# A change to a kernel

A Trainium2 kernel in raw Bass. Each change is traced through the code before it is run; then its result is given, and at the end why.

## The inputs

From the reference program:

~~~python
D_MODEL = 1024
BATCH = 1
SEQ = 256
DEPTH = 2
N_MIXERS = 3
BLOCK = 128
NORM_EPS = 1e-6
SB_HEADS = 16
SB_HEAD_DIM = 64
SB_WIDTH = SB_HEADS * SB_HEAD_DIM
MLA_HEADS = 8
MLA_NOPE_DIM = 128
MLA_ROPE_DIM = 64
MLA_QK_DIM = MLA_NOPE_DIM + MLA_ROPE_DIM
MLA_V_DIM = 128
MLA_Q_RANK = 256
MLA_KV_RANK = 128
MLA_WIDTH = MLA_HEADS * MLA_V_DIM
ROPE_THETA = 10000.0
SWA_HEADS = 16
SWA_KV_HEADS = 4
SWA_GROUP = SWA_HEADS // SWA_KV_HEADS
SWA_HEAD_DIM = 64
SWA_WINDOW = 128
SWA_WIDTH = SWA_HEADS * SWA_HEAD_DIM
DEPTH_2 = 1
GRID_W = 64
CTX_LEN = 256
N_MOD = 6
EPS = 1e-6
NEG_INF = -1e30
D_MIX = D_MODEL
NA_HEAD_DIM = 64
D_NA = D_MIX // 2
NA_HEADS = D_NA // NA_HEAD_DIM
NA_WIN_H = 8
NA_WIN_W = 16
RPB_H = 2 * NA_WIN_H - 1
RPB_W = 2 * NA_WIN_W - 1
D_HY = D_MIX // 4
HY_ORDER = 2
HY_SHORT = 3
HY_EMB = 33
HY_FILT = 64
HY_FAST_DECAY = 0.3
HY_SLOW_DECAY = 1.5
HY_TARGET = 1e-2
D_CF = D_MIX - D_NA - D_HY
CF_KERNEL = 31
D_IN = 3 * D_NA + (HY_ORDER + 1) * D_HY + 2 * D_CF
def setup_inputs(seed=0):
    out = dict(first_inputs(seed))
    for name, value in second_inputs(seed + 1).items():
        if name != "x":
            out[name + "_2"] = value
    return out
def setup_inputs(seed=0):
    import zlib
    import numpy as np
    out = dict(_drawn_inputs(seed))
    spreads = {}
    factors = {'l0_norm': 4.179,
     'l1_norm': 8.0,
     'l1_q_a_norm': 8.0,
     'l1_kv_a_norm': 8.0,
     'l1_q_head_norm': 8.0,
     'l1_k_head_norm': 8.0,
     'ctx_2': 2.844,
     'b_mod_2': 4.706,
     'norm1_g_2': 8.0,
     'norm2_g_2': 28.059,
     'na_rpb_2': 64.0,
     'hy_short_b_2': 21.529,
     'hy_filt_b1_2': 8.0,
     'hy_filt_freq_2': 8.0,
     'hy_filt_b2_2': 8.0,
     'cf_dw_b_2': 64.0,
     'cf_ln_g_2': 200.0,
     'cf_ln_b_2': 200.0,
     'final_norm_g_2': 25.26,
     'cf_dw_w_2': 3.109}
    for name, (base, spread) in spreads.items():
        noise = np.random.default_rng([zlib.crc32(name.encode()), seed]).standard_normal(out[name].shape)
        drawn = base * np.exp(spread * noise) if base else spread * noise
        out[name] = jnp.asarray(drawn.astype(out[name].dtype))
    for name, factor in factors.items():
        out[name] = (out[name] * factor).astype(out[name].dtype)
    return out
~~~

## The kernel

This version passes the check below. Parts that the changes do not touch are left out, as marked.

~~~python
import math
from contextlib import ExitStack
import numpy as np
import concourse.bass as bass
from concourse import mybir
F32 = mybir.dt.float32
F32R = mybir.dt.float32r
ALU = mybir.AluOpType
ACT = mybir.ActivationFunctionType
AX = mybir.AxisListType
T = 256
D = 1024
NEG = -1e30
NSLOT = 6
SLOT = 4096
TWO_PI = 2.0 * math.pi
MAGIC = 1.5 * 2.0 ** 23
COLS = {}
def _cols_layout():
    at = 0
    for name, n in [("l0_norm", 8), ("l1_norm", 8), ("q_a", 2), ("kv_a", 1), ("gq", 1), ("gk", 1),
                    ("b_mod", 48), ("norm1", 8), ("norm2", 8), ("final", 8), ("c", 16),
                    ("sw", 18), ("sb", 6), ("bd", 4), ("cw", 62), ("cb", 2), ("lng", 2), ("lnb", 2), ("four", 16)]:
        COLS[name] = (at, n)
        at += n
    return at
NCOL = _cols_layout()
CONST = {}
KEPT = {"n32": (0, 32), "ident": (32, 128), "iota": (160, 32)}
# ... lines 30 to 37 stand in the diff
    return at
NCONST = _const_layout()
def build_program(nc, ins, outs):
    with ExitStack() as ctx:
        _program(nc, ins, outs, ctx)
SEMS = """
ld_x0 ld_x1 ld_x2 ld_x3 ones ld_pc ld_cc ld_hf ld_row ld_ctx ld_crow ld_w0 ld_w1 ld_w2
w0_hi w0_lo w_hi w_lo proj
rms_sq rms_s1 rms_cp rms_s2 rms_rt rms_rc rms_o x_hi x_lo sp_hi sp_lo res
# ... lines 47 to 53 stand in the diff
ml_s ml_mx ml_e ml_r ml_p ml_t ml_tc ml_o ml_u
pad mix nqk nv hc_d cf_d cf_p cf_a cf_m
na_s na_mx na_e na_p na_t na_tc na_o na_u
hy_t hy_tc hy_f hy_m hy_mp hy_i hy_g
rt_p rt_d rt_w rt_a rt_tr rt_h rt_hc rt_top rt_sl rt_gm rt_x rt_xa rt_xd
me_pc me_h1 me_h2 me_h3 me_h4 me_gx me_gt me_sg me_y0 me_y1 me_sp me_sc
out
""".split()
NB = 4
NMOE = NSLOT + 6
def _pairs():
    out = [("l0_w_in", 0, 256), ("l0_w_in", 256, 256)]
    out += [("l0_w_in", a, 512) for a in (512, 1024, 1536, 3072, 3584, 2048, 2560)]
    out += [("l0_w_out", a, 512) for a in (0, 512)]
    out += [("l1_w_in", 0, 448), ("l1_w_in", 448, 512), ("l1_w_in", 960, 512)]
    out += [("l1_w_out", a, 512) for a in (0, 512)]
    out += [("w_in_2", 512, 512), ("w_in_2", 2048, 512), ("w_in_2", 2560, 256)]
    out += [("w_in_2", 1024, 512), ("w_in_2", 1536, 512), ("w_in_2", 0, 512)]
    out += [("w_out_2", a, 512) for a in (0, 512)]
    return out
PAIRS = _pairs()
FIRSTC = [0]
for _p in PAIRS:
    FIRSTC.append(FIRSTC[-1] + _p[2])
FIRST = [0]
for _p in PAIRS:
    FIRST.append(FIRST[-1] + (_p[2] + 255) // 256)
def _chunks():
# ... lines 82 to 158 left out
def _program(nc, I, O, ctx):
# ... lines 160 to 170 left out
        return (nc.sbuf_base + 31) // 32 * 32
    def pair(name, at):
        return nc.alloc_sbuf_tensor_at(name, [128, 2 * SLOT], F32, offset=at)
    pair_at = [base() + 8 * SLOT * i for i in range(3)]
    ring = [sb(f"ring{i}", SLOT, rounded=True) for i in range(NSLOT)]
    pair_at.append(base())
    late1 = sb("late1", 2 * SLOT, rounded=True)
    pair_at.append(base())
    A = sb("late0", SLOT, rounded=True)
    few_at = base()
    few = sb("few", SLOT, rounded=True)
    pair_at.append(base())
    hT = sb("hT", 8 * T, rounded=True)
    S = sb("S", 8 * T, rounded=True)
    G = sb("G", 8 * T, rounded=True)
    U = sb("U", 8 * T, rounded=True)
    pairs = [pair(f"pair{i}", at) for i, at in enumerate(pair_at)]
    xT = sb("xT", 8 * T)
    V = sb("V", 8 * T)
    R = sb("R", 11 * T, rounded=True)
    BB = late1[:, 0:8 * T]
    SPEC = late1[:, 8 * T:18 * T]
    CC = late1[:, 18 * T:18 * T + NCONST]
    CX = few[:, 0:8 * T]
    SR = few[:, 8 * T:12 * T]
    r_cx = few[:, 12 * T:13 * T]
    rowg = few[:, 13 * T:13 * T + 128]
# ... lines 198 to 203 stand in the diff
    sm = sb("sm", 216)
    rw = sb("rw", 256)
    bank = [ctx.enter_context(nc.psum_tensor(f"ps{i}", [128, 512], F32)) for i in range(8)]
    def c_(name, a=None, b=None):
        t, (at, n) = (KC, KEPT[name]) if name in KEPT else (CC, CONST[name])
        return t[:, at + (a or 0):at + (n if b is None else b)]
    def p_(name, i=0, n=1):
        at, _ = COLS[name]
        return PC[:, at + i:at + i + n]
    def v3(t, c, w=T, at=0):
        return t[:, at:at + c * w].rearrange("p (c t) -> p c t", c=c)
    def r_(ap):
        return bass.AP(twins[ap.tensor.name], ap.offset, ap.ap)
    def two(b):
        return bank[b][:, :].rearrange("p (c t) -> p c t", c=2)
    mm = lambda e, o, l, r, st, sp_=True, sk=False: e.matmul(o, l, r, start=st, stop=sp_, skip_group_check=sk)
    xc = lambda c: xT[:, c * T:(c + 1) * T]
    hc = lambda c: hT[:, c * T:(c + 1) * T]
    uc = lambda c: U[:, c * T:(c + 1) * T]
    ac = lambda c: A[:, c * T:(c + 1) * T]
    ah = lambda c: A[:, (8 + c) * T:(9 + c) * T]
    rc = lambda c: R[:, c * T:(c + 1) * T]
    gc = lambda c: G[:, c * T:(c + 1) * T]
    sc = lambda c: S[:, c * T:(c + 1) * T]
    vc = lambda c: V[:, c * T:(c + 1) * T]
    bc = lambda c: BB[:, c * T:(c + 1) * T]
    cxc = lambda c: CX[:, c * T:(c + 1) * T]
    def piece_src(use):
# ... lines 232 to 241 left out
        return I["l1_w_ukv"].unsqueeze(1), 1, 2048
# ... lines 243 to 252 left out
    def conv_hi(e, k):
# ... lines 254 to 258 left out
        e.activation(r_(h[:, :, c["a"]:c["z"]]), w[:, :, c["a"]:c["z"]], ACT.Copy).then_inc(s["w_hi"], 1)
    def conv_lo(e, k):
# ... lines 261 to 263 left out
        e.tensor_tensor(r_(w), w, r_(h), ALU.subtract).then_inc(s["w_lo"], 1)
    w0h = lambda u, i: view((u, 0))[:, 2 * i:2 * i + 2, :]
    def conv_hi0(e, i):
# ... lines 267 to 270 left out
        e.activation(r_(w0h("H", i)), w0h("W", i), ACT.Copy).then_inc(s["w0_hi"], 1)
    def conv_lo0(e, i):
        e.wait_ge(s["w0_hi"], i + 1)
        e.tensor_tensor(r_(w0h("W", i)), w0h("W", i), r_(w0h("H", i)), ALU.subtract).then_inc(s["w0_lo"], 1)
    def pe_idle(e, n, b=5):
        for _ in range(n):
            mm(e, bank[b][:, 256:384], c_("ident"), c_("ident"), True, True, True)
    def pe_idle0(e, n):
        e.wait_ge(s["pad"], 1)
        for _ in range(n):
            mm(e, bank[3][:, :], identb, b16[:, :], True, True, True)
# ... lines 282 to 333 left out
    def pe_rms_sum(e, nu, scr):
# ... lines 335 to 337 left out
        elif nu >= 2:
            e.wait_ge(s["rms_rt"], ROOTS[nu - 1])
        for c in range(8):
            e.wait_ge(s["rms_sq"], 8 * nu + c + 1)
            i = mm(e, b[32 * (c % 4):32 * (c % 4) + 32, 0:T], c_("n32"), scr(c), c < 4, c >= 4, True)
        i.then_inc(s["rms_s1"], 1)
    def pe_rms_sum4(e, cs):
        if cs[0] == 0:
            e.wait_ge(s["rms_rt"], ROOTS[3])
        for c in cs:
            e.wait_ge(s["rms_sq"], 32 + c + 1)
            i = mm(e, bank[4][32 * (c % 4):32 * (c % 4) + 32, 0:T], c_("n32"), vc(c), c < 4, c >= 2, True)
        if cs[-1] == 5:
            i.then_inc(s["rms_s1"], 1)
    def pe_rms_col(e):
# ... lines 353 to 355 left out
        for t in range(2):
            mm(e, b[:, t:t + 1], nrow(4)[:, t * 128:(t + 1) * 128], c_("n32", 0, 1), t == 0, True, True)
# ... lines 358 to 362 left out
    def pe_rms_all(e, nu):
        b = rms_bank(nu)
        e.wait_ge(s["rms_cp"], nu + 1)
        if nu in (0, 2):
            for t in range(2):
                mm(e, b[:, t:t + 1], nrow(nu)[:, t * 128:(t + 1) * 128], c_("n32", 0, 1), True, True, True)
        mm(e, b[:, T:2 * T], c_("nones"), nrow(nu), True, True, True).then_inc(s["rms_s2"], 1)
# ... lines 370 to 397 left out
    def row2(nu):
        return nrow(nu).unsqueeze(1).broadcast_to([128, 2, T])
    def dve_rms_out(e, nu, c, src, scale, out):
        e.scalar_tensor_tensor(out(c), src(c), scale(c), nrow(nu), ALU.mult, ALU.mult).then_inc(s["rms_o"], 1)
    def act_x_hi(e, c, g, hi):
        e.activation(r_(hi(c)), xc(c), ACT.Copy, scale=g(c)).then_inc(s["x_hi"], 1)
    def dve_x_lo(e, sg, c, g, hi, out):
        e.wait_ge(s["x_hi"], 8 * sg + c + 1)
        e.scalar_tensor_tensor(r_(out(c)), xc(c), g(c), r_(hi(c)), ALU.mult, ALU.subtract).then_inc(s["x_lo"], 1)
# ... lines 407 to 409 left out
    def dve_h_lo(e, sg, c, hi, out, bias):
        e.wait_ge(s["x_hi"], 8 * sg + c + 1)
        e.scalar_tensor_tensor(r_(out(c)), out(c), bias(c), r_(hi(c)), ALU.add, ALU.subtract).then_inc(s["x_lo"], 1)
    def x_ready(sg):
        return "x_lo", lambda c: 8 * sg + c + 1
    def act_split_u(e, n, c, hi):
        e.activation(r_(hi(c)), uc(c), ACT.Copy).then_inc(s["sp_hi"], 1)
    def dve_split_u(e, n, c, hi):
        e.wait_ge(s["sp_hi"], n + 1)
        e.tensor_tensor(r_(uc(c)), uc(c), r_(hi(c)), ALU.subtract).then_inc(s["sp_lo"], 1)
# ... lines 420 to 445 left out
    def pe_mod_tr(e):
        e.wait_ge(s["mod_a"], 1)
        for j in range(4):
            k = e.transpose(bank[5][:, j * 128:(j + 1) * 128], mtmp[:, j * 128:(j + 1) * 128], c_("ident"))
        k.then_inc(s["mod_t"], 1)
    def act_mod(e):
        e.wait_ge(s["mod_p"], 4)
        e.activation(mtmp, bank[5][:, :], ACT.Copy).then_inc(s["mod_a"], 1)
# ... lines 454 to 502 left out
    def pe_filters(e, step):
# ... lines 504 to 506 left out
        elif step == 2:
            e.wait_ge(s["hf_a"], 1)
            mm(e, bank[7][0:64, 0:T], w2, hf_h, True).then_inc(s["hf_p"], 1)
        elif step in (4, 5):
# ... lines 511 to 515 left out
        elif step >= 6:
# ... lines 517 to 526 left out
    def dve_filters(e, step):
        if step in (1, 3):
# ... lines 529 to 534 left out
            e.tensor_scalar(hf_k, hf_k, MAGIC, None, ALU.subtract).then_inc(s["hf_d"], 1)
# ... lines 536 to 542 left out
        elif step in (4, 5):
            t = step - 4
            o2 = lambda a: a.rearrange("p (o c) -> p o c", o=2)
            dcf = BB[:, t * 512:t * 512 + 256].unsqueeze(1).broadcast_to([128, 2, 256])
            dcb = BB[:, t * 512 + 256:t * 512 + 512].unsqueeze(1).broadcast_to([128, 2, 256])
# ... lines 548 to 553 left out
            e.tensor_tensor(diff[:, t, :], summ[:, t, :], hf_tmp, ALU.subtract).then_inc(s["hf_d"], 1)
            e.wait_ge(s["hf_d"], 17 + 4 * t)
            e.tensor_tensor(summ[:, t, :], summ[:, t, :], hf_tmp, ALU.add).then_inc(s["hf_d"], 1)
    def act_filters(e, step):
# ... lines 558 to 562 left out
        elif step >= 6:
            d = step - 6
            e.wait_ge(s["hf_p"], 7 + d)
            e.activation(HF[d][0], bank[6 + d % 2][:, :], ACT.Copy).then_inc(s["hf_a"], 1)
# ... lines 567 to 569 left out
    def dve_gate_r(e, nu, g, j):
        e.wait_ge(s["proj"], g + 1)
        e.tensor_tensor(v3(G, 8)[:, 2 * j:2 * j + 2, :], two(pb(g)), row2(nu), ALU.mult).then_inc(s["gate_r"], 1)
    def act_gate(e, n, j, tmp):
        e.wait_ge(s["gate_r"], n + 1)
        e.activation(tmp, G[:, 512 * j:512 * j + 512], ACT.Tanh, scale=0.5).then_inc(s["gate_t"], 1)
    def dve_gate(e, n, j, tmp):
        o = G[:, 512 * j:512 * j + 512]
        e.wait_ge(s["gate_t"], n + 1)
        e.scalar_tensor_tensor(o, tmp, 1.0, o, ALU.add, ALU.mult).then_inc(s["gate"], 1)
    gt0 = lambda j: U[:, 512 * j:512 * j + 512]
    gt1 = lambda j: BB[:, 512 + 512 * (j % 2):1024 + 512 * (j % 2)]
    def dve_residual(e, g, c, scale=None):
        e.wait_ge(s["proj"], g + 1)
        for n in range(2):
            o = bank[pb(g)][:, n * T:(n + 1) * T]
            if scale is None:
                e.tensor_tensor(xc(c + n), o, xc(c + n), ALU.add).then_inc(s["res"], 1)
            else:
                e.scalar_tensor_tensor(xc(c + n), o, scale(c + n), xc(c + n), ALU.mult, ALU.add).then_inc(s["res"], 1)
    sb_e1 = lambda h: R[:, (h % 4) * 384:(h % 4 + 1) * 384] if h >= 4 else (S, U)[h // 2][:, (h % 2 + 2) * 384:(h % 2 + 3) * 384]
    def sb_L(h):
        if h < 4:
            return (S, U)[h // 2][:, (h % 2) * 384:(h % 2 + 1) * 384]
        return hT[:, (h % 6) * 384:(h % 6 + 1) * 384] if h % 6 < 5 else R[:, 1536:1920]
    sb_w = lambda h: S[:, (h % 4) * 384:(h % 4 + 1) * 384]
    sb_b = lambda h: bank[(4, 5, 7, 0, 1, 2)[h % 6]]
    def pe_sb_z(e, i):
# ... lines 598 to 607 stand in the diff
        k_ = {h: A[64 * (h % 2):64 * (h % 2) + 64, (8 + h // 2) * T:(9 + h // 2) * T] for h in hs}
# ... lines 609 to 651 stand in the diff
        if i:
            e.wait_ge(s["sb_u"], i)
        else:
            e.wait_ge(s["l0_v"], 4)
        for h in hs:
            mm(e, bank[6][64 * (h % 2):64 * (h % 2) + 64, 0:256], V[:, h * 64:h * 64 + 64], sb_w(h)[:, 0:256], True, True, True)
        for h in hs:
            k = mm(e, bank[6][64 * (h % 2):64 * (h % 2) + 64, 128:256], V[:, 1024 + h * 64:1088 + h * 64], sb_w(h)[:, 256:384], False, True, True)
        k.then_inc(s["sb_o"], 1)
    def dve_sb_o(e, i):
        e.wait_ge(s["sb_o"], i + 1)
        e.wait_ge(s["gate"], i // 2 + 1)
        e.scalar_tensor_tensor(uc(i), bank[6][:, 0:256], 0.5, gc(i), ALU.mult, ALU.mult).then_inc(s["sb_u"], 1)
    lat = [S[:, 0:448], S[:, 448:896]]
    lat_sq = [S[:, 1024:1472], S[:, 1536:1984]]
    latT = v3(R, 3)
    qnT, knT = v3(A, 8), v3(A, 8, T, at=8 * T)
    qrT, krT = v3(hT, 4), v3(hT, 4, T, at=4 * T)
    qt = [S[:, 0:1536], U[:, 0:1536]]
    qrp = [S[:, 1536:2048], U[:, 1536:2048]]
    ktk = [S[:, 0:1024], U[:, 0:1024]]
    krb = [R[:, 5 * T:5 * T + 512], R[:, 7 * T:7 * T + 512]]
    sqb = krb
    ssq, ssk, scq, rk = sm[:, 64:80], sm[:, 80:96], sm[:, 96:112], sm[:, 112:128]
    pe_rope = R[:, 3 * T:3 * T + 128]
    t1 = R[:, 4 * T:4 * T + 64]
    cosd = lambda t: c_("cosd", 64 * t, 64 * t + 64)
    sind = lambda t: c_("sind", 64 * t, 64 * t + 64)
# ... lines 680 to 704 left out
    def pe_lat_tr(e):
        for t in range(2):
            e.wait_ge(s["st_d"], 2 * t + 5)
            for j in range(3):
                b, o = (6, j * T) if j < 2 else (7, 0)
                k = e.transpose(bank[b][:, o + t * 128:o + t * 128 + 128], lat[t][:, j * 128:(j + 1) * 128], c_("ident"))
        k.then_inc(s["lt_p"], 1)
    def act_lat_tr(e):
        e.wait_ge(s["lt_p"], 1)
        for j in range(3):
            b, o = (6, j * T) if j < 2 else (7, 0)
            g = p_("q_a", j) if j < 2 else p_("kv_a")
            e.activation(latT[:, j, :], bank[b][:, o:o + T], ACT.Copy, scale=g).then_inc(s["lt_a"], 1)
    def dve_kpe_rope(e):
        for t in range(2):
# ... lines 720 to 725 left out
            e.tensor_tensor(o, x_, cosd(t), ALU.mult).then_inc(s["pr_d"], 1)
            e.tensor_tensor(t1[:, 0:32], x_[:, 32:64], sind(t)[:, 0:32], ALU.mult).then_inc(s["pr_d"], 1)
            e.tensor_tensor(t1[:, 32:64], x_[:, 0:32], sind(t)[:, 32:64], ALU.mult).then_inc(s["pr_d"], 1)
# ... lines 729 to 740 left out
    def act_uq(e, n):
# ... lines 742 to 746 left out
        e.activation(qt[t][:, g * 384:(g + 1) * 384], b[:, 0:384], ACT.Copy).then_inc(s["uq_sq"], 1)
# ... lines 748 to 755 left out
    def dve_q_rope(e, t):
# ... lines 757 to 759 left out
        rg = rowg[:, 0:64].unsqueeze(1).broadcast_to([128, 8, 64])
        cb_ = cosd(t).unsqueeze(1).broadcast_to([128, 8, 64])
        sb_ = lambda a, b: sind(t)[:, a:b].unsqueeze(1).broadcast_to([128, 8, 32])
# ... lines 763 to 784 left out
    def pe_q_tr(e):
        for hp in range(4):
# ... lines 787 to 789 left out
            for n in range(4):
                h, t = 2 * hp + n // 2, n % 2
                k = e.transpose(bank[TURN[(8 + hp) % 3]][:, n * 128:(n + 1) * 128], qt[t][:, h * 192:h * 192 + 128], c_("ident"))
            k.then_inc(s["tr_p"], 1)
    def act_q_tr(e):
        for hp in range(4):
            e.wait_ge(s["tr_p"], hp + 1)
            e.activation(A[:, 2 * hp * T:(2 * hp + 2) * T], bank[TURN[(8 + hp) % 3]][:, :], ACT.Copy, scale=p_("gq")).then_inc(s["tr_a"], 1)
    def pe_qr_tr(e):
        for t in range(2):
            e.wait_ge(s["qr_d"], 5 * t + 5)
            wait_turn(e, 12 + t)
            for n in range(4):
                k = e.transpose(bank[TURN[(12 + t) % 3]][:, n * 128:(n + 1) * 128], qrp[t][:, n * 128:(n + 1) * 128], c_("ident"))
# ... lines 804 to 817 left out
    def act_ukv(e, n):
# ... lines 819 to 823 left out
        e.activation(ktk[t][:, g * 256:(g + 1) * 256].rearrange("p (h d) -> p h d", h=2), bb[:, :, 0:128], ACT.Copy).then_inc(s["uk_sq"], 1)
# ... lines 825 to 835 left out
    def dve_rk(e):
# ... lines 837 to 844 left out
        for t in range(2):
            pr = pe_rope[:, 64 * t:64 * t + 64].unsqueeze(1).broadcast_to([128, 8, 64])
            rb = rk[:, 8 * t:8 * t + 8].unsqueeze(2).broadcast_to([128, 8, 64])
            e.tensor_tensor(krb[t].rearrange("p (h d) -> p h d", h=8), pr, rb, ALU.mult).then_inc(s["kt_d"], 1)
        for t in range(2):
            kt3 = ktk[t].rearrange("p (h d) -> p h d", h=8)
            rb = rk[:, 8 * t:8 * t + 8].unsqueeze(2).broadcast_to([128, 8, 128])
# ... lines 852 to 857 left out
    def pe_k_tr(e):
        e.wait_ge(s["gate_r"], 6)
        pe_idle(e, 0, 3)
        for t in range(2):
            e.wait_ge(s["kt_d"], t + 1)
            wait_turn(e, 22 + t)
            for n in range(4):
                k = e.transpose(bank[TURN[(22 + t) % 3]][:, n * 128:(n + 1) * 128], krb[t][:, n * 128:(n + 1) * 128], c_("ident"))
# ... lines 866 to 868 left out
        for hp in range(4):
# ... lines 870 to 872 left out
            for n in range(4):
                h, t = 2 * hp + n // 2, n % 2
                k = e.transpose(bank[TURN[(24 + hp) % 3]][:, n * 128:(n + 1) * 128], ktk[t][:, h * 128:h * 128 + 128], c_("ident"))
            k.then_inc(s["tr_p"], 1)
    def act_k_tr(e):
        for t in range(2):
            e.wait_ge(s["tr_p"], 7 + t)
            e.activation(krT[:, :, t * 128:(t + 1) * 128], bank[TURN[(22 + t) % 3]][:, :].rearrange("p (c t) -> p c t", c=4), ACT.Copy).then_inc(s["tr_a"], 1)
        for hp in range(4):
            e.wait_ge(s["tr_p"], 9 + hp)
            e.activation(A[:, (8 + 2 * hp) * T:(10 + 2 * hp) * T], bank[TURN[(24 + hp) % 3]][:, :], ACT.Copy, scale=p_("gk")).then_inc(s["tr_a"], 1)
# ... lines 884 to 887 left out
    def pe_ml_s(e, h):
        b = bank[h % 3]
        p0 = 64 * (h % 2)
        q, k_ = qnT[:, h, :], knT[:, h, :]
        qr = hT[p0:p0 + 64, (h // 2) * T:(h // 2 + 1) * T]
        kr = hT[p0:p0 + 64, (4 + h // 2) * T:(5 + h // 2) * T]
        if h == 0:
            e.wait_ge(s["tr_d"], 2)
            e.wait_ge(s["b16"], 2)
            e.wait_ge(s["gate"], 8)
# ... lines 898 to 900 left out
        mm(e, b[:, 0:128], q[:, 0:128], k_[:, 0:128], True, True, True)
        mm(e, b[:, 128:384], q[:, 128:256], k_[:, 0:256], False, True, True)
        mm(e, b[:, 0:128], identb, causb, False, True, True)
        mm(e, b[:, 256:384], identb, causb, False, True, True)
# ... lines 905 to 917 left out
    def act_ml_exp(e, h):
# ... lines 919 to 923 left out
        for t in range(2):
            a, z = RNG[t]
            e.activation(ml_pb(h)[:, a:z], bank[h % 3][:, a:z], ACT.Exp, bias=s8(h, 2 + t),
# ... lines 927 to 934 left out
    def pe_ml_t(e, h):
# ... lines 936 to 939 left out
        for j in range(3):
            k = e.transpose(b[:, j * 128:(j + 1) * 128], p[:, j * 128:(j + 1) * 128], c_("ident"))
        k.then_inc(s["ml_t"], 1)
    def act_ml_t(e, h):
# ... lines 944 to 946 left out
        e.activation(ml_pt(h), bank[(3, 4)[h % 2]][:, 0:384], ACT.Copy).then_inc(s["ml_tc"], 1)
# ... lines 948 to 965 left out
    def act_mix(e, i):
        g = (34, 35, 36, 41, 42)[i]
        e.wait_ge(s["proj"], g + 1)
        if i == 1:
            e.activation(CF[:, :, 15:271], two(pb(g)), ACT.Copy).then_inc(s["mix"], 1)
        elif i == 2:
            e.activation(tg, two(pb(g)), ACT.Tanh, scale=0.5).then_inc(s["mix"], 1)
        else:
            c = (4, 0, 0, 0, 2)[i]
            e.activation(HU[:, c:c + 2, 1:257], two(pb(g)), ACT.Copy).then_inc(s["mix"], 1)
# ... lines 976 to 1006 left out
    def act_nqk(e, i):
        g, c = ((30, 8), (31, 10), (32, 4), (33, 6), (43, 0), (44, 2))[i]
        e.wait_ge(s["proj"], g + 1)
        e.activation(qkT[:, c:c + 2, :], two(pb(g) if i < 5 else 5), ACT.Copy, scale=0.125 if i >= 4 else 1.0).then_inc(s["nqk"], 1)
    def act_nv(e, i):
# ... lines 1012 to 1014 left out
        e.activation(V[:, t * 512:(t + 1) * 512], bank[pb(g)][:, :], ACT.Copy).then_inc(s["nv"], 1)
# ... lines 1016 to 1020 left out
    def pe_hy_t(e, n):
# ... lines 1022 to 1026 left out
        for c in range(2):
            for t in range(2):
                o = bank[6][:, t * 256 + c * 128:t * 256 + c * 128 + 128]
                k = e.transpose(o, hy_z[:, c, t * 128:(t + 1) * 128], c_("ident"))
        k.then_inc(s["hy_t"], 1)
    def act_hy_t(e, n):
        e.wait_ge(s["hy_t"], n + 1)
        e.activation(hy_Z, two(6), ACT.Copy).then_inc(s["hy_tc"], 1)
# ... lines 1035 to 1055 left out
    def pool_hy_mul(e, n):
        e.wait_ge(s["hy_m"], 5 * n + 2)
        e.tensor_tensor(hy_Y[:, 0:2, :], hy_Y[:, 0:2, :], hy_tmp, ALU.subtract).then_inc(s["hy_mp"], 1)
# ... lines 1059 to 1075 left out
    def pe_cf_mean(e):
        e.wait_ge(s["cf_d"], 64)
        for c in range(2):
            k = mm(e, bank[7][:, 0:T], c_("nones"), cy[:, c, :], c == 0, c == 1)
# ... lines 1080 to 1087 left out
    def pe_cf_var(e):
        e.wait_ge(s["cf_a"], 1)
        e.wait_ge(s["hy_m"], 5)
        for c in range(2):
            k = mm(e, bank[6][:, 0:T], c_("nones"), cf8[:, c, :], c == 0, c == 1)
# ... lines 1093 to 1127 left out
    def pe_na_s(e, i):
# ... lines 1129 to 1143 left out
        for u, h in us.items():
            k = mm(e, na_b(u)[:, 0:256], c_("ident"), na_bias(h)[:, t * 256:(t + 1) * 256], False, True, True)
# ... lines 1146 to 1152 left out
    def act_na_exp(e, i):
        for u in (2 * i, 2 * i + 1):
# ... lines 1155 to 1157 left out
            e.activation(na_pb(u), na_b(u)[:, :], ACT.Exp, bias=s4(u, 1), accum_out=s4(u, 2)).then_inc(s["na_e"], 1)
# ... lines 1159 to 1164 left out
    def pe_na_t(e, i):
        for u in (2 * i, 2 * i + 1):
# ... lines 1167 to 1170 left out
            for j in range(4):
                k = e.transpose(b[:, j * 128:(j + 1) * 128], na_pb(u)[:, j * 128:(j + 1) * 128], c_("ident"))
            k.then_inc(s["na_t"], 1)
    def act_na_t(e, i):
        for u in (2 * i, 2 * i + 1):
# ... lines 1176 to 1178 left out
            e.activation(na_pt(u), bank[3 + u % 2][:, :], ACT.Copy).then_inc(s["na_tc"], 1)
# ... lines 1180 to 1203 left out
    io = c_("iota").unsqueeze(1).broadcast_to([128, 2, 32])
# ... lines 1205 to 1211 left out
    def dve_router_w(e):
        e.wait_ge(s["ld_row"], 32)
        e.wait_ge(s["mod_d"], 32)
        e.tensor_tensor(rw_t, rw3, sh2.broadcast_to([128, 8, 32]), ALU.mult).then_inc(s["rt_w"], 1)
        e.wait_ge(s["gain"], 3)
        e.tensor_tensor(rw3, rw3, gs[:, 16:24].unsqueeze(2).broadcast_to([128, 8, 32]), ALU.mult).then_inc(s["rt_w"], 1)
        e.wait_ge(s["rt_w"], 1)
        e.tensor_reduce(rw_s, rw_t.rearrange("p c e -> p e c"), AX.X, ALU.add).then_inc(s["rt_w"], 1)
    def pe_router_b(e):
        e.wait_ge(s["rt_w"], 3)
        e.wait_ge(s["hy_g"], 8)
        mm(e, bank[6][:, 0:32], c_("nones"), rw_s, True).then_inc(s["rt_p"], 1)
# ... lines 1224 to 1240 left out
    def dve_softmax(e):
# ... lines 1242 to 1248 left out
        e.tensor_tensor(a3, a3, mx[:, 0:2].unsqueeze(2).broadcast_to([128, 2, 16]), ALU.subtract).then_inc(s["rt_d"], 1)
# ... lines 1250 to 1254 left out
        e.tensor_tensor(a3, a3, mx[:, 2:4].unsqueeze(2).broadcast_to([128, 2, 16]), ALU.mult).then_inc(s["rt_d"], 1)
    def act_softmax(e):
        e.wait_ge(s["rt_d"], 5)
        e.activation(aff, aff, ACT.Exp).then_inc(s["rt_a"], 1)
    def pe_aff_tr(e):
        e.wait_ge(s["rt_d"], 8)
        for t in range(2):
            k = e.transpose(bank[1][0:16, t * 128:(t + 1) * 128], a3[:, t, :], c_("ident"))
        k.then_inc(s["rt_tr"], 1)
    def pe_tokens(e, ns):
        for n in ns:
# ... lines 1266 to 1268 left out
            for c in range(c0, c0 + 4):
                e.wait_ge(s["res"], 16 + c + 1)
                k = e.transpose(bank[2 + n % 2][:, (c - c0) * 128:(c - c0 + 1) * 128], xc(c)[:, t * 128:(t + 1) * 128], c_("ident"))
            k.then_inc(s["rt_h"], 1)
    def act_tokens(e):
        for n in range(4):
# ... lines 1275 to 1278 left out
            e.activation(V[:, t * 1024 + c0 * 128:t * 1024 + c0 * 128 + 512], bank[2 + n % 2][:, :], ACT.Copy,
# ... lines 1280 to 1295 left out
    def pe_slot_tr(e):
        e.wait_ge(s["rt_top"], 11)
        for t in range(2):
            k = e.transpose(bank[5][:, t * 16:(t + 1) * 16], slot[:, t * 128:(t + 1) * 128], c_("ident")[0:16, 0:16])
        k.then_inc(s["rt_sl"], 1)
    def dve_onehot(e, ex):
# ... lines 1302 to 1310 left out
        at = at.rearrange("p (t e) -> p t e", t=2)[:, :, ex:ex + 1].broadcast_to([128, 2, 32])
# ... lines 1312 to 1349 left out
    def dve_gather(e, ex):
# ... lines 1351 to 1353 left out
        e.tensor_tensor(x3, bank[6][:, 0:256].rearrange("p (c j) -> p c j", c=8),
                        gs[:, 16:24].unsqueeze(2).broadcast_to([128, 8, 32]), ALU.mult).then_inc(s["rt_xd"], 1)
        e.wait_ge(s["rt_xd"], 2 * ex + 1)
        e.tensor_tensor(x3, x3, sh2.broadcast_to([128, 8, 32]), ALU.add).then_inc(s["rt_xd"], 1)
    ysb, hs, ht, sg = R[:, 0:1024], R[:, 1024:1536], R[:, 1536:2048], R[:, 2048:2304]
# ... lines 1359 to 1387 left out
    def sp_expert(e, q):
        if q < 2:
            e.wait_ge(s["proj"], LAST[21])
        elif q == 2:
            e.wait_ge(s["hy_m"], 10)
            e.wait_ge(s["na_s"], 4)
        elif q == 3:
            e.wait_ge(s["na_s"], 8)
            e.wait_ge(s["cf_m"], 12)
        elif q == 4:
            e.wait_ge(s["hy_g"], 8)
            e.wait_ge(s["rt_p"], 1)
        elif q == 6:
            e.wait_ge(s["na_o"], 8)
        elif q == 7:
            e.wait_ge(s["proj"], LAST[22])
        elif q == 9:
            e.wait_ge(s["proj"], LAST[23])
        elif q in (12, 13):
            e.wait_ge(s["me_pc"], q - 11)
        elif q >= 188:
# ... lines 1409 to 1433 left out
    def act_expert_h(e, ex):
# ... lines 1435 to 1437 left out
        e.activation(hs, bank[2 * (ex % 2)][:, :], ACT.Tanh, scale=0.5).then_inc(s["me_h1"], 1)
    def dve_expert_h(e, ex):
        h = hs
# ... lines 1441 to 1477 left out
    def pe_expert_t(e, ex):
# ... lines 1479 to 1481 left out
        for t in range(2):
            k = e.transpose(bank[7][:, t * 128:(t + 1) * 128], gx[:, t * 128:(t + 1) * 128], c_("ident"))
        k.then_inc(s["me_gt"], 1)
    def act_expert_t(e, ex):
# ... lines 1486 to 1488 left out
        e.activation(sg, bank[7][:, 0:256], ACT.Copy).then_inc(s["me_sg"], 1)
    def pool_expert(e, ex):
# ... lines 1491 to 1493 left out
        for t in range(2):
            src = gm(ex)[:, t, :].unsqueeze(1).broadcast_to([128, 4, 32])
# ... lines 1496 to 1530 left out
    def act_expert_y(e, ex, j):
        o, y = y_part(e, ex, j)
        e.activation(o, y, ACT.Copy).then_inc(s["me_y0"], 1)
# ... lines 1534 to 1550 left out
    def act_out_root(e):
# ... lines 1552 to 1554 left out
        e.activation(rn, rn, ACT.Exp, scale=-0.5).then_inc(s["rms_rc"], 1)
# ... lines 1556 to 1561 left out
    def dve_out(e, i):
# ... lines 1563 to 1566 left out
        e.tensor_tensor(o, o, rn.unsqueeze(1).broadcast_to([128, 2, T]), ALU.mult).then_inc(s["rms_o"], 1)
# ... lines 1568 to 1570 left out
    def sp_program(e):
# ... lines 1572 to 1581 left out
        e.dma_start(SR[:, :], I["crow"].broadcast_to([128, 1024])).then_inc(s["ld_crow"], 16)
# ... lines 1583 to 1592 left out
        for u in loads[4:]:
            issue(u)
            if u == ("W", 12):
                e.dma_start(rowg[:, :], I["rowg"].broadcast_to([128, 128])).then_inc(s["ld_row"], 16)
# ... lines 1597 to 1609 left out
    def pe_program(e):
        X0 = dict(hi=rc, lo=hc)
        X1 = dict(hi=ah, lo=hc)
        XM = dict(hi=ac, lo=uc)
# ... lines 1614 to 1623 left out
        pe_filters(e, 0)
        pe_proj(e, 2, **X0)
        pe_proj(e, 3, **X0)
        pe_proj(e, 4, **X0)
        pe_filters(e, 2)
        pe_proj(e, 5, **X0)
        pe_rms_sum(e, 1, gc)
        pe_proj(e, 6, **X0)
        pe_rms_all(e, 1)
        pe_proj(e, 7, **X0)
        pe_filters(e, 4)
        pe_proj(e, 8, **X0)
        pe_filters(e, 5)
        pe_proj(e, 9, **X0)
        pe_filters(e, 6)
        pe_filters(e, 7)
        pe_proj(e, 10, **X0)
        pe_filters(e, 8)
        pe_proj(e, 11, **X0)
        pe_filters(e, 9)
        pe_tok(e, 12, **X0)
        pe_filters(e, 10)
        pe_sb_z(e, 0)
        pe_tok(e, 13, **X0)
        pe_sb_z(e, 1)
        pe_tok(e, 14, **X0)
        pe_tok(e, 15, **X0)
        for i in range(11):
# ... lines 1652 to 1658 stand in the diff
                pe_sb_z(e, i)
            if 0 <= i - 3 < 8:
                pe_sb_o(e, i - 3)
            if i == 9:
                pe_proj(e, 16, cs=(2, 3, 4), first=False, last=False, **XB)
        pe_proj(e, 16, cs=(5, 6), first=False, last=False, **XB)
        pe_proj(e, 16, cs=(7,), first=False, **XB)
        for g in range(17, 20):
            pe_proj(e, g, **XM)
        e.wait_ge(s["res"], 4)
        pe_tok(e, 20, ready=x_ready(1), **X1)
        pe_rms_sum(e, 2, sc)
        pe_tok(e, 21, **X1)
        pe_rms_all(e, 2)
        pe_proj(e, 22, **X1)
        pe_lat_tr(e)
        pe_proj(e, 23, **X1)
        pe_uq(e)
        pe_proj(e, 24, **X1)
        pe_proj(e, 25, **X1)
        pe_q_tr(e)
        pe_mod(e, 0)
        pe_qr_tr(e)
        pe_mod(e, 1)
        pe_ukv(e)
        pe_mod(e, 2)
        pe_mod(e, 3)
# ... lines 1686 to 1803 left out
    def act_program(e):
# ... lines 1805 to 1817 left out
                act_x_hi(e, c, lambda c: p_("l0_norm", c), rc)
        conv(2)
        for c in range(8):
            act_rms_sq(e, 0, c, xc, vc)
        conv(4)
        act_crow(e)
        act_cvec(e)
        act_rms_root(e, 0)
        conv(6)
        act_filters(e, 1)
        e.wait_ge(s["row_d"], 1)
        e.wait_ge(s["ld_ctx"], 16)
        conv(8)
        for c in range(8):
            act_rms_sq(e, 1, c, cxc, gc)
        act_filters(e, 3)
        conv(10)
        act_rms_root(e, 1)
        conv(12)
        e.wait_ge(s["hf_d"], 22)
        act_gate(e, 0, 0, gt0(0))
        act_gate(e, 1, 1, gt0(1))
        conv(14)
        act_filters(e, 6)
        act_filters(e, 7)
        act_gate(e, 2, 2, gt0(2))
        act_filters(e, 8)
# ... lines 1845 to 1850 stand in the diff
            p, t = 5 + i // 2, i % 2
            e.wait_ge(s["proj"], g + 1)
            if i == 0:
                wait_col(e, 0)
            e.activation(V[:, t * 1024 + (p - 5) * 512:t * 1024 + (p - 5) * 512 + 512], bank[pb(g)][:, :], ACT.Copy,
                         scale=r_col(0, t, 1)).then_inc(s["l0_v"], 1)
        def act_sb_u(e, c):
            e.wait_ge(s["sb_u"], c + 1)
            act_split_u(e, c, c, ac)
        ev_v(0)
        e.preload_act_table_set("natural_log_exp_and_others")
        act_sb_z(e, 0)
        act_sb_z(e, 1)
        ev_v(1)
        act_sb_z(e, 2)
        conv(18)
        act_sb_z(e, 3)
        ev_v(2)
        ev_v(3)
        for i in range(11):
            if 0 <= i - 2 < 8:
                act_sb_c(e, 2 * i - 4)
                if i == 9:
                    act_sb_u(e, 3)
                    act_sb_u(e, 4)
                act_sb_c(e, 2 * i - 3)
            if i == 7:
                act_sb_u(e, 0)
                act_sb_u(e, 1)
            if i == 8:
                act_sb_u(e, 2)
            if 2 <= i < 8:
                act_sb_z(e, 2 * i)
                act_sb_z(e, 2 * i + 1)
        for c in (5, 6, 7):
            act_sb_u(e, c)
        conv(20)
        for g in range(16, 20):
            if g == 18:
                conv(22)
            for c in (2 * g - 32, 2 * g - 31):
                e.wait_ge(s["res"], c + 1)
                act_x_hi(e, c, lambda c: p_("l1_norm", c), ah)
            for c in (2 * g - 32, 2 * g - 31):
# ... lines 1895 to 1902 stand in the diff
            e.activation(lat[t], bank[(20 + t) % NB][:, 0:448], ACT.Copy, scale=r_col(2, t, 1)).then_inc(s["lat"], 1)
        act_lat_stats(e)
        act_lat_tr(e)
        conv(26)
        act_gate(e, 4, 0, gt1(0))
        act_gate(e, 5, 1, gt1(1))
        for n in range(8):
            act_uq(e, n)
        act_scq(e)
        act_q_tr(e)
        e.wait_ge(s["gate"], 6)
        act_gate(e, 6, 2, gt1(0))
        act_gate(e, 7, 3, gt1(1))
        for n in range(8):
            act_ukv(e, n)
        act_rk(e)
        act_mod(e)
        act_k_tr(e)
        for i in range(11):
            if i >= 5:
                e.wait_ge(s["ml_u"], i - 4)
                act_split_u(e, 8 + i - 5, i - 5, ac)
            if i == 7:
                act_ml_t(e, 5)
            if i < 8:
                act_ml_exp(e, i)
            if 0 <= i - 2 < 8 and i != 7:
# ... lines 1930 to 1932 left out
        for c in (6, 7):
            e.wait_ge(s["ml_u"], c + 1)
            act_split_u(e, 8 + c, c, ac)
        conv(30)
        e.wait_ge(s["mod_t"], 1)
        e.wait_ge(s["gate"], 8)
# ... lines 1939 to 2020 left out
    def dve_program(e):
# ... lines 2022 to 2052 left out
        ev_qk(4)
        dve_filters(e, 3)
        dve_rms_copy(e, 1)
        dve_mod(e, 4, 3)
        ev_qk(5)
        conv(10)
        ev_qk(6)
        dve_rms_inv(e, 1)
        ev_qk(7)
        dve_filters(e, 4)
        conv(12)
        for j in range(4):
            dve_gate_r(e, 0, 8 + j, j)
            if j == 0:
                dve_filters(e, 5)
            dve_mod(e, 5, j)
            if j:
                dve_gate(e, j - 1, j - 1, gt0(j - 1))
            if j == 2:
                conv(14)
        dve_gate(e, 3, 3, gt0(3))
        conv(16)
        dve_mod(e, 6, 0)
        dve_mod(e, 6, 1)
        wait_filters(e)
        dve_sb_z(e, 0)
        dve_sb_z(e, 1)
        dve_mod(e, 6, 2)
# ... lines 2081 to 2099 stand in the diff
                dve_split_u(e, 0, 0, ac)
                dve_split_u(e, 1, 1, ac)
            if i >= 9:
                dve_split_u(e, i - 4, i - 4, ac)
        dve_split_u(e, 7, 7, ac)
        conv(20)
        for g in range(16, 20):
            dve_residual(e, g, 2 * (g - 16))
            if g == 17:
                dve_mod(e, 7, 0)
                dve_mod(e, 7, 1)
                dve_mod(e, 7, 2)
                conv(22)
            for c in (2 * g - 32, 2 * g - 31):
                dve_x_lo(e, 1, c, lambda c: p_("l1_norm", c), ah, hc)
        dve_mod(e, 7, 3)
        conv(24)
        dve_rms_copy(e, 2)
        dve_rms_inv(e, 2)
        dve_lat_stats(e)
        dve_kpe_rope(e)
        dve_gate_r(e, 2, 22, 0)
        conv(26)
        dve_gate_r(e, 2, 23, 1)
        dve_gate(e, 4, 0, gt1(0))
        dve_gate(e, 5, 1, gt1(1))
        for n in range(8):
            dve_uq(e, n)
# ... lines 2128 to 2142 left out
        for i in range(11):
# ... lines 2144 to 2153 left out
            if i == 10:
                dve_split_u(e, 13, 5, ac)
                dve_split_u(e, 14, 6, ac)
# ... lines 2157 to 2159 left out
            if 5 <= i < 10:
                dve_split_u(e, 8 + i - 5, i - 5, ac)
            if i == 2:
                dve_mod(e, 9, 3)
        dve_split_u(e, 15, 7, ac)
# ... lines 2165 to 2204 left out
        for i in range(11):
# ... lines 2206 to 2231 left out
            if i == 8:
                dve_split_u(e, 16, 6, gc)
                dve_split_u(e, 17, 7, gc)
                dve_hy_gate(e, 1)
                dve_split_u(e, 18, 4, gc)
                dve_split_u(e, 19, 5, gc)
        for c in range(4):
            dve_split_u(e, 20 + c, c, gc)
# ... lines 2240 to 2250 left out
            dve_onehot(e, ex + 1)
            dve_expert_h(e, ex)
            if ex:
                for i in range(4):
                    dve_scatter(e, ex - 1, i)
            dve_gather(e, ex + 1)
            dve_expert_y(e, ex, 1)
        for i in range(4):
            dve_scatter(e, 14, i)
        dve_expert_h(e, 15)
        dve_scatter(e, 15, 0)
        dve_out_gain(e, 0)
        dve_expert_y(e, 15, 1)
        dve_scatter(e, 15, 1)
        dve_out_gain(e, 1)
        dve_scatter(e, 15, 2)
        dve_expert_y(e, 15, 3)
        dve_out_gain(e, 2)
        dve_scatter(e, 15, 3)
        dve_out_gain(e, 3)
        for i in range(4):
            dve_out(e, i)
    def pool_program(e):
        e.memset(b16[:, :], 1.0).then_inc(s["pad"], 1)
        e.memset(c_("n32"), -1.0).then_inc(s["ones"], 1)
        e.memset(c_("nones"), -1.0).then_inc(s["ones"], 1)
        e.memset(epsc, 1e-6).then_inc(s["pad"], 1)
# ... lines 2278 to 2285 stand in the diff
        e.memset(CF[:, :, 0:15], 0.0).then_inc(s["pad"], 1)
        e.memset(CF[:, :, 271:286], 0.0).then_inc(s["pad"], 1)
        pool_hy_mul(e, 0)
        pool_hy_mul(e, 1)
        e.wait_ge(s["rt_p"], 2)
        e.memset(rw[:, 128:256], -1.0).then_inc(s["ones"], 1)
        for ex in range(16):
            pool_expert(e, ex)
    block = ctx.enter_context(nc.Block())
    @block.sync
    def _(eng):
        sp_program(eng)
    @block.gpsimd
    def _(eng):
        pool_program(eng)
    @block.scalar
    def _(eng):
        act_program(eng)
    @block.vector
    def _(eng):
        dve_program(eng)
    @block.tensor
    def _(eng):
        pe_program(eng)
def _constants():
    f = np.float64
    p = np.arange(128)
# ... lines 2313 to 2321 stand in the diff
    inv = (np.float32(10000.0) ** (-np.arange(half, dtype=np.float32) / np.float32(half))).astype(np.float32)
    ang = (np.arange(T, dtype=np.float32)[:, None] * inv[None, :]).astype(np.float32).astype(f)
    cos = np.concatenate([np.cos(ang), np.cos(ang)], 1)
    sin = np.concatenate([-np.sin(ang), np.sin(ang)], 1)
    c["cosd"] = np.concatenate([cos[:128], cos[128:]], 1)
    c["sind"] = np.concatenate([sin[:128], sin[128:]], 1)
    s = np.arange(T)
    k = np.arange(T)
    th = 2 * math.pi * ((s[:, None] * k[None, :]) % 512) / 512
    Fre, Fim = np.cos(th), -np.sin(th)
    alt = np.where(s % 2 == 0, 1.0, -1.0)
    Fimn = Fim.copy()
    Fimn[:, 0] = alt
    fw = np.concatenate([Fre, Fimn], 1)
    c["fwd"] = np.concatenate([fw[:128], fw[128:]], 1)
    ny = Fre[:, :128].copy()
    ny[:, 0] = alt
    c["nyq"] = np.concatenate([ny[:128], ny[128:]], 1)
    wt = np.where(k == 0, 1.0, 2.0)[:, None] / 512
    Gre = wt * np.cos(th.T)
    Gim = -(2.0 / 512) * np.sin(th.T)
    Gim[0] = alt / 512
    g = np.concatenate([Gre, Gim], 0)
    c["inv"] = np.concatenate([g[i * 128:(i + 1) * 128] for i in range(4)], 1)
    out = np.zeros((128, NCONST - 128), np.float32)
    for name, (at, n) in CONST.items():
        if name != "nones":
            out[:, at - 128:at - 128 + n] = c[name].astype(np.float32)
    kept = np.zeros((128, NKEPT - 32), np.float32)
    for name in ("ident", "iota"):
        at, n = KEPT[name]
        kept[:, at - 32:at - 32 + n] = c[name].astype(np.float32)
    t = np.arange(T, dtype=np.float32)[:, None] / np.float32(T - 1)
    fb = np.linspace(1e-4, 15, 16, dtype=np.float32)[None, :]
    angf = (fb * np.float32(TWO_PI) * np.arange(T, dtype=np.float32)[:, None] / np.float32(T)).astype(f)
    z = np.concatenate([t.astype(f), np.cos(angf), -np.sin(angf)], 1).T.astype(np.float32)
    rate = np.abs(np.linspace(math.log(1e-2) / 1.5, math.log(1e-2) / 0.3, 256, dtype=np.float32)).astype(f)
    dec = np.exp(-t.astype(f) * rate[None, :])
    decb = dec.copy()
    decb[0] = 0
    d = np.concatenate([dec[:128], decb[:128], dec[128:], decb[128:]], 1).astype(np.float32)
    return out, kept, np.ascontiguousarray(z), d
def _cols(inp):
    out = np.zeros((128, NCOL), np.float32)
# ... lines 2366 to 2369 left out
    put("four", (np.arange(128)[:, None] % 32 == np.arange(16)[None, :]).astype(np.float32))
# ... lines 2371 to 2389 left out
def _pieces(inp):
# ... lines 2391 to 2396 left out
    return np.concatenate(out)
def _window(rpb):
# ... lines 2399 to 2403 left out
    dc = np.where(seen, np.clip(col[None, :] - col[:, None] + 15, 0, 30), 31)
    b = np.pad(rpb, ((0, 0), (0, 0), (0, 1)), constant_values=np.float32(NEG))[:, dr, dc]
    b = b.reshape(2, 4, 2, 128, T).transpose(0, 3, 1, 2, 4)
    return np.ascontiguousarray(b).reshape(2, 128, 2048)
def kernel(**inputs):
# ... lines 2409 to 2412 left out
    arr = {
# ... lines 2414 to 2419 left out
        "rowg": np.concatenate([inp["l1_q_head_norm"][128:], inp["l1_k_head_norm"][128:]])[None, :],
# ... lines 2421 to 2444 left out
~~~

## The check

Each version is built for the chip and then run in the instruction-level simulator with its race detector on. The run must end, and the outputs must be finite and agree with the reference within bounds. A version can fail by a data race, a semaphore race, a deadlock, NaN or inf, wrong values, a read of memory that it has not written, or a refusal by the build. The simulator fills memory that was never written with NaN and refuses most reads of bytes that still belong to an earlier tile.

## Change 1, to the kernel above

~~~diff
--- before.py
+++ after.py
@@ -30,8 +30,8 @@
 NKEPT = 192
 def _const_layout():
     at = 0
-    for name, n in [("nones", 128), ("ntri", 128), ("m01", 128),
-                    ("cap", 384), ("caus", 128), ("cosd", 128), ("sind", 128),
+    for name, n in [("nones", 128), ("ntri", 128),
+                    ("cap", 128), ("caus", 128), ("cosd", 128), ("sind", 128),
                     ("fwd", 1024), ("nyq", 256), ("inv", 1024)]:
         CONST[name] = (at, n)
         at += n
@@ -47,7 +47,7 @@
 cv_dve cv_act row_a row_d mod_p mod_a mod_t mod_0 mod_d gain
 hf_p hf_d hf_a hf_z
 l0_qk l0_v gate_r gate_t gate
-sb_z sb_mn sb_ln sb_L sb_c sb_min sb_a sb_o sb_u
+sb_z sb_mn sb_ln sb_L sb_c sb_a sb_o sb_u
 b16 lat st_a st_d lt_p lt_a pr_d
 uq_p uq_sq uq_r qr_d sq_d sq_a tr_p tr_a tr_d
 uk_p uk_sq uk_r uk_v rk_d rk_a kt_d
@@ -198,6 +198,7 @@
     fp = few[0:64, 15 * T:15 * T + 3]
     b16 = nc.alloc_sbuf_tensor_at("b16", [128, 512], mybir.dt.bfloat16, offset=few_at + 4 * (13 * T + 128))
     identb, causb = b16[:, 0:128], b16[:, 128:256]
+    capb = b16[:, 256:512].rearrange("p (a t) -> p a t", a=2)
     KC = sb("KC", NKEPT)
     PC = sb("PC", NCOL)
     mod = sb("mod", 96)
@@ -598,10 +599,11 @@
         hs = (2 * i, 2 * i + 1)
         e.wait_ge(s["l0_qk"], 5 + i // 2)
         if i >= 3:
-            e.wait_ge(s["sb_min"], 2 * i - 4)
+            e.wait_ge(s["sb_a"], 2 * i - 4)
         elif i == 0:
             e.wait_ge(s["hf_a"], 7)
             e.wait_ge(s["rms_rt"], ROOTS[1])
+            e.wait_ge(s["b16"], 4)
         else:
             e.wait_ge(s["l0_v"], 2 * i - 1)
         q = {h: A[64 * (h % 2):64 * (h % 2) + 64, (h // 2) * T:(h // 2 + 1) * T] for h in hs}
@@ -609,43 +611,38 @@
         for h in hs:
             mm(e, sb_b(h)[:, 0:256], k_[h][:, 0:128], q[h], True, True, True)
         for h in hs:
-            k = mm(e, sb_b(h)[:, 256:384], k_[h][:, 128:256], q[h][:, 128:256], False, True, True)
+            mm(e, sb_b(h)[:, 256:384], k_[h][:, 128:256], q[h][:, 128:256], False, True, True)
+        for h in hs:
+            k = mm(e, sb_b(h)[:, 0:384].rearrange("p (a t) -> p a t", a=3)[:, 0:3:2, :], identb, capb, False, True, True)
         k.then_inc(s["sb_z"], 1)
     def dve_sb_z(e, h):
         e.wait_ge(s["sb_z"], h // 2 + 1)
+        if h >= 4:
+            e.wait_ge(s["sb_L"], h - 3)
+        elif h == 2:
+            e.wait_ge(s["gate"], 4)
+        e.tensor_scalar(sb_e1(h), sb_b(h)[:, 0:384], 30.0, None, ALU.min).then_inc(s["sb_mn"], 1)
+    def dve_sb_L(e, h):
+        e.wait_ge(s["sb_ln"], 2 * h + 2)
         if h >= 6:
             e.wait_ge(s["sb_c"], h - 5)
-        e.tensor_scalar(sb_L(h), sb_b(h)[:, 0:384], 0.0, None, ALU.max).then_inc(s["sb_mn"], 1)
-        e.wait_ge(s["sb_mn"], 2 * h + 1)
-        if h >= 4:
-            e.wait_ge(s["sb_L"], 2 * h - 7)
-        e.scalar_tensor_tensor(sb_e1(h), sb_b(h)[:, 0:384], 0.0, sb_L(h), ALU.min, ALU.subtract).then_inc(s["sb_mn"], 1)
+        e.tensor_tensor(sb_L(h), sb_e1(h), sb_b(h)[:, 0:384], ALU.max).then_inc(s["sb_L"], 1)
     def act_sb_z(e, h):
-        e.wait_ge(s["sb_mn"], 2 * h + 2)
+        e.wait_ge(s["sb_mn"], h + 1)
         e.activation(sb_e1(h), sb_e1(h), ACT.Exp).then_inc(s["sb_ln"], 1)
         e.wait_ge(s["sb_ln"], 2 * h + 1)
         e.activation(sb_e1(h), sb_e1(h), ACT.Ln, bias=1.0).then_inc(s["sb_ln"], 1)
-    def pool_sb_z(e, h):
-        L = sb_L(h)
-        L3 = L.rearrange("p (a t) -> p a t", a=3)[:, 0:3:2, :]
-        e.wait_ge(s["sb_ln"], 2 * h + 2)
-        e.tensor_tensor(L, L, sb_e1(h), ALU.add).then_inc(s["sb_L"], 1)
-        e.wait_ge(s["sb_L"], 2 * h + 1)
-        e.tensor_tensor(L3, L3, c_("m01").unsqueeze(1).broadcast_to([128, 2, 128]), ALU.mult).then_inc(s["sb_L"], 1)
     def pe_sb_c(e, h):
         b, L = sb_b(h), sb_L(h)
-        e.wait_ge(s["sb_L"], 2 * h + 2)
+        e.wait_ge(s["sb_L"], h + 1)
         mm(e, b[:, 0:256], c_("ntri"), L[:, 0:256], False, True, True)
         mm(e, b[:, 128:256], c_("nones"), L[:, 256:384], False, True, True)
         mm(e, b[:, 256:384], c_("ntri"), L[:, 256:384], False, True, True).then_inc(s["sb_c"], 1)
-    def dve_sb_c(e, h):
+    def act_sb_c(e, h):
         e.wait_ge(s["sb_c"], h + 1)
         if h >= 4:
             e.wait_ge(s["sb_o"], (h - 4) // 2 + 1)
-        e.tensor_tensor(sb_w(h), sb_b(h)[:, 0:384], c_("cap"), ALU.min).then_inc(s["sb_min"], 1)
-    def act_sb_c(e, h):
-        e.wait_ge(s["sb_min"], h + 1)
-        e.activation(sb_w(h), sb_w(h), ACT.Exp).then_inc(s["sb_a"], 1)
+        e.activation(sb_w(h), sb_b(h)[:, 0:384], ACT.Exp).then_inc(s["sb_a"], 1)
     def pe_sb_o(e, i):
         hs = (2 * i, 2 * i + 1)
         e.wait_ge(s["sb_a"], 2 * i + 2)
@@ -1652,7 +1649,7 @@
             if 0 <= i - 2 < 8:
                 pe_sb_c(e, 2 * i - 4)
                 if i == 9:
-                    e.wait_ge(s["sb_min"], 11)
+                    e.wait_ge(s["sb_a"], 11)
                     pe_proj(e, 16, cs=(0, 1), last=False, **XB)
                 pe_sb_c(e, 2 * i - 3)
             if 2 <= i < 8:
@@ -1845,6 +1842,10 @@
         act_gate(e, 3, 3, gt0(3))
         act_filters(e, 9)
         conv(16)
+        e.activation(identb, c_("ident"), ACT.Copy).then_inc(s["b16"], 1)
+        e.activation(causb, c_("caus"), ACT.Copy).then_inc(s["b16"], 1)
+        for t in range(2):
+            e.activation(capb[:, t, :], c_("cap"), ACT.Copy).then_inc(s["b16"], 1)
         act_filters(e, 10)
         def ev_v(i):
             g = 12 + i
@@ -1895,8 +1896,6 @@
                 act_rms_sq(e, 2, c, xc, sc)
         conv(24)
         act_rms_root(e, 2)
-        e.activation(identb, c_("ident"), ACT.Copy).then_inc(s["b16"], 1)
-        e.activation(causb, c_("caus"), ACT.Copy).then_inc(s["b16"], 1)
         wait_col(e, 2)
         for t in range(2):
             e.wait_ge(s["proj"], 21 + t)
@@ -2081,19 +2080,19 @@
         dve_mod(e, 6, 3)
         dve_sb_z(e, 2)
         dve_sb_z(e, 3)
+        dve_sb_L(e, 0)
+        dve_sb_L(e, 1)
         conv(18)
         for i in range(11):
-            if 0 <= i - 2 < 8:
-                dve_sb_c(e, 2 * i - 4)
-                if i == 9:
-                    dve_split_u(e, 2, 2, ac)
-                dve_sb_c(e, 2 * i - 3)
-                if i == 9:
-                    dve_split_u(e, 3, 3, ac)
-                    dve_split_u(e, 4, 4, ac)
             if 2 <= i < 8:
                 dve_sb_z(e, 2 * i)
                 dve_sb_z(e, 2 * i + 1)
+            if 2 <= i < 9:
+                dve_sb_L(e, 2 * i - 2)
+                dve_sb_L(e, 2 * i - 1)
+            if i == 9:
+                for c in (2, 3, 4):
+                    dve_split_u(e, c, c, ac)
             if 0 <= i - 3 < 8:
                 dve_sb_o(e, i - 3)
             if i == 8:
@@ -2278,8 +2277,6 @@
         e.memset(c32, 32.0).then_inc(s["pad"], 1)
         e.wait_ge(s["hf_a"], 5)
         e.memset(KB[0:1, 0, :], 0.0).then_inc(s["hf_z"], 1)
-        for h in range(16):
-            pool_sb_z(e, h)
         e.wait_ge(s["proj"], 30)
         e.memset(HU[:, :, 0:1], 0.0).then_inc(s["pad"], 1)
         e.memset(HU[:, :, 257:258], 0.0).then_inc(s["pad"], 1)
@@ -2313,9 +2310,7 @@
     c = {}
     c["ident"] = np.eye(128)
     c["ntri"] = -(p[:, None] >= p[None, :]).astype(f)
-    c["m01"] = (p[:, None] < p[None, :]).astype(f)
-    cap = np.where(p[:, None] < p[None, :], 0.0, NEG)
-    c["cap"] = np.concatenate([cap, np.zeros((128, 128)), cap], 1)
+    c["cap"] = np.where(p[:, None] < p[None, :], 0.0, NEG)
     c["caus"] = np.where(p[None, :] <= p[:, None], 0.0, NEG)
     c["iota"] = np.tile(np.arange(1, 33), (128, 1))
     half = 32
~~~

### Trace

1. Hunks in order.
 - Const layout: `m01` goes, `cap` shrinks from 384 to 128 columns.
 - `SEMS` loses `sb_min`.
 - `capb` names b16 columns 256:512 as `[128, 2, 128]`.
 - `pe_sb_z` waits on `sb_a` (i >= 3) or `b16` >= 4 (i = 0), and adds a bf16 matmul per head into columns 0:128 and 256:384.
 - `dve_sb_z` becomes one min with 30; the new `dve_sb_L` does a max; `sb_mn` and `sb_L` count once per head.
 - `pool_sb_z` and `dve_sb_c` go; `act_sb_c` reads PSUM.
 - Projection 16 waits `sb_a` >= 11.
 - The b16 copies move up behind ACT's `conv(16)`.
 - The DVE loop is reordered, the Pool loop is dropped, and `_constants` follows.

2. Constants. The sum is 5*128 for nones, ntri, cap, caus and cosd, 128 for sind, and 2304 for the transforms: 3072. CC starts at 18T = 4608 and ends at 7680 of 8192. `c["cap"]` is [128,128], matching n = 128. All reads go by name.

3. Who owns b16 256:512? b16 starts at word 13T+128 = 3456 of `few` and takes 256 words, to 3712. `rowg` ends at 3456 and `fp` starts at 3840. Pool's `memset(b16[:, :], 1.0)` and `pe_idle0` already use all 512 columns. ACT now writes earlier. Does this race with PE's idle reads? The printed PE program from `pe_filters(e, 0)` to `pe_mod(e, 3)` calls no `pe_idle0`, and ACT has by then waited for filter matmuls behind any earlier call. Matmuls complete in program order, as the Trainium skill's TensorE page states, so those reads are finished. Calls in omitted lines are unseen.

4. Are `caus` and `cap` loaded when ACT reads them at the new place? `act_filters(e, 6)` to `(e, 9)` come first and wait `hf_p` >= 7 and up. Their matmuls use the transform constants of CC, so PE had to wait for that load; its exact wait line is left out. The same applies to KC's `ident`, whose load line is hidden.

5. Can `b16` >= 4 deadlock PE at `pe_sb_z(0)`? The same branch waits `hf_a` >= 7. Steps 1 and 3 and 6 to 10 give seven increments, so 7 is `act_filters(e, 10)`, which sits behind the copies and behind `conv(16)` on ACT. The new wait adds no dependency on anything later. `pe_ml_s` waits 2 of a count now ending at 4; ACT alone increments, and PE has already passed 4.

6. PSUM accumulation. The first matmul starts the bank at 0:256, the second overwrites 256:384 with clear bits and sets them, and the cap matmul adds to 0:128 and 256:384, all set. The `0:3:2` slice is thirds 0 and 2, the diagonal blocks. `identb` and `capb` are both bf16, 256 columns move, and the output is fp32 in one bank. Zero times -1e30 stays zero, so no NaN. Then `k.then_inc` sits on the last matmul of both heads.

7. Arithmetic. For z <= 30, e1 = ln(1+exp(z)) >= z, so max gives softplus. For z > 30, max gives z, with softplus differing by under 1e-13. Masked: exp(-1e30) = 0, ln 1 = 0, max(0, -1e30) = 0, what `m01` produced. exp(30) is about 1e13, finite. After the sums, a masked score stays near -1e30 and Exp gives 0. Unmasked, z minus a sum containing its own L is at most rounding above 0, so the missing clip at 0 cannot overflow.

8. Banks. `sb_b` repeats every 6 heads. `pe_sb_z(3)` writes the banks of heads 0 and 1 and waits `sb_a` >= 2; i = 7 reuses heads 8 and 9 and waits 10. The DVE max of a bank precedes `pe_sb_c` through `sb_L` >= h+1, and ACT's read follows `sb_c`. Projection 16's threshold 11 names the same heads with the new last reader.

9. SBUF reuse.
 - e1(4) in R is written after `sb_z` >= 3, behind `pe_tok(15)` on PE; e1(8) waits `sb_L` >= 5, so L(4) has read e1(4).
 - L(12) on L(6) at hT[0:384] waits `sb_c` >= 7. L(11) on L(5) waits 6.
 - w(0) and w(1) overlay L(0) and L(1) and wait `sb_c`. w(2) overlays e1(0), whose reader `dve_sb_L(0)` is behind `sb_c` >= 3. w(4) waits `sb_o` >= 1.
 - `dve_sb_o(0)` writes U[0:256] over L(2); `pe_sb_o(0)` follows `pe_sb_c(3)`.
 - At h = 2, `gate` >= 4 was reached by DVE's earlier `dve_gate(e, 3, ...)`.

10. Does the loop order lock? Before the loop: DVE z 0..3, L 0, 1. At i = 2, PE does c(0), c(1), z(2); DVE z(4), z(5), then L(2), L(3), needing `sb_ln` 6 and 8 from ACT's preloop. At i = 5, PE z(5) needs `sb_a` 6, ACT's c(5) at i = 4, which needs PE c(5) at i = 4 and L(5) at DVE i = 3. DVE z(11) needs `sb_L` 8, and L(7) was done at i = 4. At i = 7, z(15) needs 12, and L(11) was at i = 6. At i = 8, L(14) and L(15) use ACT's z at i = 7.

11. The tail. At i = 9, PE does c(14), waits `sb_a` 11, and projects chunks 0 and 1, split by DVE at i = 8. ACT does c(14), u(3), u(4), c(15); u(4) needs `dve_sb_o(4)` at DVE i = 7. DVE's splits 2, 3, 4 need ACT's u(4), which does not need PE's c(15). Split 5 needs `act_sb_u(5)` after c(15), which PE reaches. No cycle appears.

12. Removed Pool block. Its `sb_ln` waits vanish, but the following memsets of HU wait `proj` >= 30, far behind all of this phase on PE. `dve_sb_L` takes one PSUM and one SBUF input, both legal for VectorE. Its e1 bytes were written by ACT's Ln, closed by `sb_ln` >= 2h+2.

13. Weighing. No fault follows from the printed lines. The riskiest new access is ACT writing b16 early and PE reading `capb`; `e.wait_ge(s["b16"], 4)` closes the read. What remains open is the hidden load waits and hidden tenants of b16's upper half. The forecast is a pass.

Verdict before the run: it passes the check (chance of passing: 82 in 100).

### Result

The version passed the check. It also gave the right result on a Trainium2 chip.

## Why change 1 passed

A near version failed with a data race:

~~~text
RaceCondition: Single-core race (core 0)
WRITE(U) without proper synchronization with prior op READ(U) which is DVE instruction #87, but this WRITE is only synchronized with DVE instructions through #84.
Prior Instruction I-1559 : DVE TensorScalarPtr wait:S[s_gate_t]>=3 out=[dt.float32@G_set+1024:[[2048, 128], [1, 512]]] in=[dt.float32@U_set+1024:[[2048, 128], [1, 512]], 1, dt.float32@G_set+1024:[[2048, 128], [1, 512]]] op0=AluOpType.add reverse0=False op1=AluOpType.mult reverse1=False apply_transpose=False is_tensor_scalar_addr=False is_scalar_tensor_tensor=True is_tensor_tensor_scan=False negate_second_output=False  update:S[s_gate]++1
[cut]
~~~

From that version to this one:

~~~diff
--- before.py
+++ after.py
@@ -620,4 +620,6 @@
         if h >= 4:
             e.wait_ge(s["sb_L"], h - 3)
+        elif h == 2:
+            e.wait_ge(s["gate"], 4)
         e.tensor_scalar(sb_e1(h), sb_b(h)[:, 0:384], 30.0, None, ALU.min).then_inc(s["sb_mn"], 1)
     def dve_sb_L(e, h):
~~~

The easiest place to break is the first write of `sb_e1(2)`. It is U[768:1152], and it overlaps `gt0(2)`, U[1024:1536], at 1024:1152. `dve_gate(e, 2, 2, gt0(2))` reads those bytes as `tmp`. In the kernel before, the e1 write waited `e.wait_ge(s["sb_mn"], 2 * h + 1)`, an increment by a later DVE instruction than the gates. The single min drops that wait. The lines `elif h == 2:` and `e.wait_ge(s["gate"], 4)` replace it: the fourth `gate` increment comes after the read of `gt0(2)`. `sb_e1(3)`, U[1152:1536], comes later on the same queue.

The near version differs only by those two lines. Its message names DVE instruction #87, waiting `S[s_gate_t]>=3` and reading `U_set+1024` over 512 elements: exactly `gt0(2)`. The writer is synchronized only through #84. The writer is cut from the message; likely it is the min of `dve_sb_z(e, 2)`.

The deciding rule, that queue position on DVE alone does not order a write after a read, comes from the message.

The trace in hindsight. The forecast was right, but the trace closed the deciding risk only in part. Step 9 says "At h = 2, `gate` >= 4 was reached by DVE's earlier `dve_gate(e, 3, ...)`", which settles that the wait cannot hang. It never sets `sb_e1(2)`, U[768:1152], against `gt0(2)`, U[1024:1536], nor asks which removed wait covered that pair. Step 13 names `capb` as the riskiest access instead.

Recounted: CC ends at 7680, `capb` ends at word 3712, and the `sb_a`, `sb_L` and `sb_c` thresholds match. Steps 3, 4 and 5 rested partly on left-out lines; the simulator pass settles their doubts about loads and tenants of b16 for the checker, and the chip run gave the right result.

To carry over. When a change merges two instructions of one engine and drops the semaphore wait between them, list every earlier reader that the dropped wait also covered, including readers of an overlapping scratch view on the same engine, and find the wait that covers each now.
